# A change to a kernel

A Trainium2 kernel in raw Bass. Each change is traced through the code before it is run; then its result is given, and at the end why.

## The inputs

From the reference program:

~~~python
D_MODEL = 1024
BATCH = 1
SEQ = 1024
DEPTH = 2
DEC_BATCH = 1
DEC_SEQ = 32
PAST_LEN = 1024
CHUNK = 64
Q_BLOCK = 128
N_EVEN = (DEPTH + 1) // 2
N_ODD = DEPTH // 2
MLA_HEADS = 8
MLA_Q_LORA = 256
MLA_KV_LORA = 128
MLA_NOPE = 64
MLA_ROPE = 32
MLA_V = 64
ROPE_THETA = 10000.0
MLA_SCALE = (MLA_NOPE + MLA_ROPE) ** -0.5
SWA_HEADS = 8
SWA_KV_HEADS = 2
SWA_HD = 64
WINDOW = 128
WINDOW_CHUNKS = WINDOW // CHUNK
SWA_SCALE = SWA_HD ** -0.5
DSA_HEADS = 8
DSA_KV_HEADS = 2
DSA_HD = 128
IDX_HEADS = 8
IDX_DIM = 64
TOPK_MAX = 256
DSA_SCALE = DSA_HD ** -0.5
IDX_W_SCALE = (IDX_HEADS * IDX_DIM) ** -0.5
EVEN_IN = MLA_Q_LORA + MLA_KV_LORA + MLA_ROPE + (SWA_HEADS + 2 * SWA_KV_HEADS) * SWA_HD
EVEN_OUT = MLA_HEADS * MLA_V + SWA_HEADS * SWA_HD
ODD_IN = (DSA_HEADS + 2 * DSA_KV_HEADS) * DSA_HD + IDX_HEADS * IDX_DIM + IDX_DIM + IDX_HEADS
ODD_OUT = DSA_HEADS * DSA_HD
D_FF = 2816
CONV_W = 3
REL_BUCKETS = 32
REL_MAX_DIST = 1024
REL_HEADS = 8
LN_EPS = 1e-5
~~~

The reference program's inputs, by name, type and shape:

~~~text
x_prompt: float32 [1, 1024, 1024]
x_sample: float32 [1, 32, 1024]
cache_mla_latent: float32 [1, 1, 1024, 128]
cache_mla_kpe: float32 [1, 1, 1024, 32]
cache_swa_k: float32 [1, 1, 128, 2, 64]
cache_swa_v: float32 [1, 1, 128, 2, 64]
cache_dsa_k: float32 [1, 1, 1024, 2, 128]
cache_dsa_v: float32 [1, 1, 1024, 2, 128]
cache_dsa_idx_k: float32 [1, 1, 1024, 64]
state_ffn_conv: float32 [2, 1, 2, 5632]
c_prompt: float32 [1, 1024]
c_sample: float32 [1, 1024]
rel_bias: float32 [32, 8]
w_ada: float32 [2, 1024, 6144]
b_ada: float32 [2, 6144]
ln_mix_g: float32 [2, 1024]
ln_mix_b: float32 [2, 1024]
ln_ffn_g: float32 [2, 1024]
ln_ffn_b: float32 [2, 1024]
w_in_even: float32 [1, 1024, 1184]
g_q_lora: float32 [1, 256]
g_kv_lora: float32 [1, 128]
w_uq: float32 [1, 256, 768]
w_ukv: float32 [1, 128, 1024]
swa_sinks: float32 [1, 8]
w_out_even: float32 [1, 1024, 1024]
w_in_odd: float32 [1, 1024, 2120]
w_out_odd: float32 [1, 1024, 1024]
ffn_w_in: float32 [2, 1024, 5632]
ffn_conv_w: float32 [2, 3, 5632]
ffn_conv_b: float32 [2, 5632]
ffn_w_out: float32 [2, 2816, 1024]
~~~

## The kernel

This version passes the check below. Parts that the changes do not touch are left out, as marked.

~~~python
from contextlib import ExitStack, contextmanager
import math
import numpy as np
import concourse.bass as bass
from concourse import mybir
F32 = mybir.dt.float32
F32R = mybir.dt.float32r
I32 = mybir.dt.int32
BF16 = mybir.dt.bfloat16
ALU = mybir.AluOpType
ACT = mybir.ActivationFunctionType
AX = mybir.AxisListType
P = 128
D = 1024
KT = D // P
TP, TS = 1024, 32
N = TP + TS
NTOK = 3
HALF = 4
NT = N // NTOK
# ... lines 21 to 25 left out
LN_EPS, RMS_EPS = 1e-5, 1e-6
ALPHA = float(np.float32(4.0 ** 0.25))
FF = 2816
FT = FF // P
HEADS = 8
MLA_SCALE = 96 ** -0.5
SWA_SCALE = 64 ** -0.5
DSA_SCALE = 128 ** -0.5
IDX_W_SCALE = (8 * 64) ** -0.5
TOPK = 256
NKEYS = TP + PAST + TS
SWA_COLS = TP + P + TS
# ... lines 38 to 47 left out
    def link(self, ins, standing=None):
# ... lines 49 to 53 left out
    def wait(self, standing=None):
# ... lines 55 to 58 left out
    def loop(self, rounds, per, first=0):
# ... lines 60 to 66 left out
class Machine:
    def __init__(self, nc, ctx, dram):
        self.nc, self.ctx, self.d, self.held = nc, ctx, dram, []
        sb = self.sb
        self.xT = sb("xT", [P, KT, N])
        self.hT = None
        self.mods = sb("mods", [P, 96, 2])
        self.lnp = sb("lnp", [P, 2, 4, KT])
        self.ones = sb("ones", [P, P])
        self.ident = sb("ident", [P, P])
        self.convp = sb("convp", [P, 2, FT, 8])
        self.convs = sb("convs", [P, 2, FT, 4])
        self.convo = sb("convo", [P, 2, FT, 8])
# ... lines 80 to 82 left out
        self.eps = sb("eps", [P, 1])
        self.fold = sb("fold", [P, KT, 2])
        self.cond = sb("cond", [P, KT, 32])
        self.bada = sb("bada", [P, 96, 2])
        self.pick = sb("pick", [P, 2])
        self.ps = ctx.enter_context(nc.psum_tensor("ps", [P, 8, 512], F32))
        self.biasd = nc.dram_tensor("rel_scratch", [HEADS, COPIES, REL_LEN], F32, kind="Internal").ap()
        self.stored, self.stores = nc.alloc_semaphore(name="outputs_stored"), 0
        self.xsave = nc.dram_tensor("x_scratch", [P, KT, N], F32, kind="Internal").ap()
    def sb(self, name, shape, ctx=None, dtype=F32):
        return (ctx or self.ctx).enter_context(self.nc.sbuf_tensor("t_" + name, shape, dtype))
    def store(self, sp, to, src):
        sp.dma_start(to, src).then_inc(self.stored, 16)
# ... lines 96 to 103 left out
def spread(ap, k):
    return ap.unsqueeze(1).broadcast_to([ap.shape[0], k, ap.shape[1]])
def segments(t):
    out = []
    for s, (a, b) in enumerate(SEQS):
        lo, hi = max(a, t * NT), min(b, (t + 1) * NT)
        if lo < hi:
            out.append((s, lo - t * NT, hi - lo))
    return out
def toeplitz(m, tile, j0, width, rows=P, heads=(0, HEADS)):
# ... lines 114 to 119 left out
def down_stage(m, tag, wd, rhs, layer, part, ctx, restore=False):
    nc, ps = m.nc, m.ps
    raw = m.sb("wdraw" + tag, [P, 2, KT, P], ctx)
    wh = m.sb("wdh" + tag, [P, 2, KT, P], ctx, F32R)
# ... lines 124 to 131 stand in the diff
    ROUNDS = KT // 2
    pieces = [(0, slice(0, HALF)), (0, slice(HALF, KT))] + [(t, slice(0, KT)) for t in range(1, NTOK)]
    with nc.Block() as block:
# ... lines 135 to 146 left out
        def _(pool):
            def high(i, u):
                pool.wait_ge(loaded[u], i * 16 + 16)
                if not isinstance(i, int):
                    pool.wait_ge(S["ready"], i * BANKS + (u - 1) * NTOK)
                    pool.sem_inc(S["turns"], 1)
                nc.gpsimd.tensor_copy(wh[:, u], raw[:, u]).then_inc(S["w_hi"], 1)
# ... lines 154 to 173 left out
        def _(pe):
            def tiles(i, first):
                for u in range(2):
                    pe.wait_ge(S["w_lo"], i * 2 + (u + 1))
                    for t in range(NTOK):
# ... lines 179 to 181 left out
                        for k in range(KT):
                            if first and u == 0 and (k == 0 or t == 0 and k == HALF):
                                pe.wait_ge(S["x_lo"], t + 2 if t else k // HALF + 1)
# ... lines 185 to 188 left out
                        mm.then_inc(S["ready"], 1)
# ... lines 190 to 195 stand in the diff
                dve.wait_ge(S["w_hi"], i * 2 + (u + 1))
                nc.vector.tensor_tensor(wlo[:, u], raw[:, u], wh[:, u].bitcast(F32), ALU.subtract).then_inc(S["w_lo"], 1)
            def tiles(i, last):
                for u in range(2):
                    for t in range(NTOK):
                        bank = u * NTOK + t
                        dve.wait_ge(S["ready"], i * BANKS + (bank + 1))
                        for s, c0, cn in segments(t):
                            x = m.xT[:, bass.ds(i * 2 + u, 1), t * NT + c0:t * NT + c0 + cn] \
                                .rearrange("p a n -> p (a n)")
# ... lines 206 to 211 stand in the diff
                if n in (0, 3):
                    low(0, n // 3)
                cols = slice(t * NT, (t + 1) * NT)
# ... lines 215 to 231 stand in the diff
            self.shift, self.scale = m.mods[:, base:base + KT], m.mods[:, base + KT:base + 2 * KT]
        self.gain, self.bias = m.lnp[:, layer, 2 * part], m.lnp[:, layer, 2 * part + 1]
# ... lines 234 to 260 stand in the diff
                .then_inc(S["folded"], 1)
            pool.wait_ge(S["folded"], 2)
            nc.gpsimd.tensor_tensor(self.shift, self.shift, m.fold[:], ALU.add).then_inc(S["folded"], 1)
            nc.gpsimd.tensor_tensor(self.scale, self.scale, self.gain.unsqueeze(2).broadcast_to(twice), ALU.mult) \
                .then_inc(S["folded"], 1)
            pool.wait_ge(S["folded"], 4)
            nc.gpsimd.tensor_scalar(self.both, self.both, ALPHA, None, ALU.mult).then_inc(S["folded"], 1)
        for tile, _, loaded, high, split_done in self.ahead:
# ... lines 269 to 274 stand in the diff
            sp.dma_start(tile, source).then_inc(loaded, 16)
        if self.final:
            for t in range(NTOK):
                sp.wait_ge(S["y_act"], t + 1)
                sp.dma_start(m.d["yT"][:, 0:self.YSHARE, cols[t]], m.xT[:, 0:self.YSHARE, cols[t]]) \
                    .then_inc(S["stored"], 16)
                sp.wait_ge(S["y_dve"], t + 1)
                sp.dma_start(m.d["yT"][:, self.YSHARE:KT, cols[t]], m.xT[:, self.YSHARE:KT, cols[t]]) \
                    .then_inc(S["stored"], 16)
# ... lines 284 to 371 stand in the diff
            between()
# ... lines 373 to 393 stand in the diff
        norm = Norm(m, layer, part, m.sb(f"rs{layer}{part}", [P, N], c), split, final, ahead)
        with nc.Block() as block:
# ... lines 396 to 401 stand in the diff
            @block.gpsimd
            def _(pool):
                norm.gpsimd(pool)
# ... lines 405 to 413 left out
def row(tile, at):
    if isinstance(at, int):
        return tile[:, at]
    return tile[:, bass.ds(at, 1)].rearrange("p a n -> p (a n)")
# ... lines 418 to 437 left out
        tiles = downs = 0
        for kind, j, n, f in self.items:
# ... lines 440 to 442 left out
def ffn_stage(m, layer, hh, hl, ring, ctx, norm):
    nc, ps, d = m.nc, m.ps, m.d
# ... lines 445 to 448 left out
    UNITS = 2 * NTOK
# ... lines 450 to 453 left out
    raw, wh, wlo, loaded, w_hi = ring
# ... lines 455 to 462 stand in the diff
    def rounds(eng, kind, n, body, uniform, entry=False):
# ... lines 464 to 475 left out
    with nc.Block() as block:
# ... lines 477 to 499 left out
        def _(pool):
            def used(item, r, b):
                kind, j, n, f, tiles, downs = item
# ... lines 503 to 524 left out
                        pool.sem_inc(S["turns"], 1)
                        nc.gpsimd.tensor_copy(wh[:, b, 0:k], raw[:, b, 0:k]).then_inc(S["w_hi"], 1)
# ... lines 527 to 534 left out
                        pool.sem_inc(S["turns"], 1)
# ... lines 536 to 541 left out
        def _(pe):
# ... lines 543 to 555 left out
                                pe.wait_ge(S["w_lo"], tiles + b + 1)
# ... lines 557 to 562 left out
            def entry():
                for unit, bank in enumerate(ENTRY):
                    b, t = divmod(bank, NTOK)
                    if unit < 2:
                        pe.wait_ge(S["w_lo"], b + 1)
                    for half in range(KT // HALF):
                        pe.wait_ge(norm.S["low"], KT // HALF * t + half + 1)
# ... lines 570 to 575 stand in the diff
                    slots = [plan.slot(j + k) for k in range(n)]
                    if kind == "up" and tiles == 0 and isinstance(r, int) and r == 0:
                        return entry()
                    if kind == "down" and f == 3 and isinstance(r, int) and r == 0:
                        return last_part_start(j, n, tiles, slots)
                    for b in range(2):
                        i = tiles + 2 * r + b
                        pe.wait_ge(S["w_lo"], i + 1)
                        for t in range(NTOK):
# ... lines 585 to 596 left out
                            else:
                                ups = plan.starts[f + 1] + 1 if f < 3 else FT
                                if first:
                                    if b == 0 and t == 0:
                                        pe.wait_ge(S["gated"], j + n)
                                    wait(pe, S["u_moved"], (ups - 1) * UNITS + bank + 1)
                                else:
                                    pe.wait_ge(S["added"], downs * (KT * NTOK) + r * UNITS + (bank + 1 - UNITS))
# ... lines 605 to 610 stand in the diff
            act.wait_ge(S["zeroed"], 1)
            for kind, j, n, f, tiles, downs in plan.walk():
                if kind == "down":
                    continue
                def body(r):
                    at = j + r
                    act.wait_ge(S["staged"], at + 1)
                    for unit in range(UNITS):
                        q = ENTRY[unit] if tiles == 0 and isinstance(r, int) else unit
                        half, t = divmod(q, NTOK)
# ... lines 621 to 625 left out
                    act.wait_ge(S["u_moved"], (at + 1) * UNITS)
                    wait(act, S["gated"], at)
                    for half in range(2):
                        nc.scalar.activation(y[:, half], u_[:, half, 0:YW], ACT.Identity,
                                             bias=cp[:, 4 * half + 3:4 * half + 4],
                                             scale=cp[:, 4 * half:4 * half + 1]).then_inc(S["tap0"], 1)
# ... lines 632 to 639 stand in the diff
                rounds(act, kind, n, body, tiles > 0)
        @block.vector
        def _(dve):
            chain = Chain(dve, S["chain"])
            def split_lo(kind, n, i, b):
                k = KT if kind == "up" else n
                dve.wait_ge(S["w_hi"], i + 1)
# ... lines 647 to 653 left out
            for at_item, (kind, j, n, f, tiles, downs) in enumerate(items):
# ... lines 655 to 698 left out
                def down(r):
                    for b in range(2):
                        following(r, b)
                        for t in range(NTOK):
                            bank = b * NTOK + t
                            dve.wait_ge(S["down_ready"], downs * (KT * NTOK) + r * UNITS + (bank + 1))
                            for s, c0, cn in segments(t):
                                cols = slice(t * NT + c0, t * NT + c0 + cn)
                                tile = r * 2 + b
                                if isinstance(r, int):
                                    x, g = m.xT[:, tile, cols], m.mods[:, gate + tile, s:s + 1]
                                else:
                                    x = m.xT[:, bass.ds(tile, 1), cols].rearrange("p a n -> p (a n)")
# ... lines 712 to 721 stand in the diff
                for r in range(lo):
                    body(r)
                if hi > lo:
                    if hi - lo == 1:
                        body(lo)
                    else:
                        with chain.loop(hi, per, lo) as r:
# ... lines 729 to 734 stand in the diff
        self.nk = sum(t[1] for t in key_tiles)
# ... lines 736 to 739 left out
        self.per = 16 if wide else 4
        self.groups = -(-len(key_tiles) // self.per)
        at, self.offsets = 0, []
# ... lines 743 to 754 left out
        self.rows = slice(0, kb.nq)
def attention_stage(m, tag, blocks, kind, q_of, k_of, v_of, dv, rows, out_tile, bias_w=0, bias_of=None,
                    bias_added=None, sink=False, sels=None, out=None, osb=None, unrolled=False, prepare=None, beside=None):
    nc, ps = m.nc, m.ps
# ... lines 759 to 762 left out
    S = {n: m.sem(f"{tag}_{n}") for n in names}
# ... lines 764 to 796 left out
        def slots(eng, p, slot, chain=None, per=0, peel=False):
# ... lines 798 to 826 left out
                    eng.sem_inc(S["turns"], 1)
# ... lines 828 to 965 left out
                def normed(p, t, u):
                    kb, nq, n = p["kb"], p["kb"].nq, count(p, t, u)
                    act.wait_ge(S["o_ready"], n + 1)
                    act.wait_ge(S["inv_ready"], n + 1)
                    cols = bass.ds((t + 4 * u) * dv, dv)
                    nc.scalar.activation(osb[0:nq, p["n"] % 2, cols], ps[0:nq, kb.o_banks[u], 0:dv], ACT.Copy,
                                         scale=stat[0:nq, u, 3:4]).then_inc(S["o_moved"], 1)
# ... lines 973 to 1007 left out
                        dve.sem_inc(S["turns"], 1)
# ... lines 1009 to 1026 left out
                def inverse(p, t, u):
                    nq, n = p["kb"].nq, count(p, t, u)
                    dve.wait_ge(S["p_ready"], n + 1)
                    wait(dve, S["o_moved"], n - 1)
                    if sink:
                        chain.link(nc.vector.tensor_tensor(stat[0:nq, u, 2:3], stat[0:nq, u, 2:3],
                                                           stat[0:nq, u, 4:5], ALU.add))
                    nc.vector.reciprocal(stat[0:nq, u, 3:4], stat[0:nq, u, 2:3]).then_inc(S["inv_ready"], 1)
# ... lines 1035 to 1059 left out
ADA_EARLY, ADA_ALL = 16, 24
# ... lines 1061 to 1064 left out
        mm = nc.tensor.matmul(ps[g:g + 32, bank, :], m.cond[:, k], w[:, j], start=k < 4, stop=k >= 4)
# ... lines 1066 to 1068 left out
        mm = nc.tensor.matmul(ps[:, bank, at + 2 * j:at + 2 * j + 2], row[:, P * j:P * (j + 1)], m.pick[:],
                              start=True, stop=True)
# ... lines 1071 to 1073 left out
    to, bias = m.mods[:, tile:tile + n], m.bada[:, tile:tile + n]
# ... lines 1075 to 1078 left out
    nc, ps = m.nc, m.ps
# ... lines 1080 to 1089 left out
    total = m.sb("swatotal", [P, 2, HEADS], ctx)
    names = ("sunk", "hi", "lo", "cut", "s_ready", "top_ready", "p_ready", "t_ready", "t_moved", "o_ready", "inverted",
             "o_normed", "turned", "out")
    S = {n: m.sem("swa_" + n) for n in names}
# ... lines 1094 to 1107 left out
            nc.gpsimd.tensor_copy(bh[:], btile[:]).then_inc(S["hi"], 1)
# ... lines 1109 to 1224 left out
            def normed(n):
                kb = blocks[n]
                dve.wait_ge(S["p_ready"], 2 * PAIRS * (n + 1))
                nc.vector.reciprocal(total[0:kb.nq, n % 2], total[0:kb.nq, n % 2]).then_inc(S["inverted"], 1)
                dve.wait_ge(S["inverted"], n + 1)
                dve.wait_ge(S["o_ready"], PAIRS * (n + 1))
                if n >= 2:
                    dve.wait_ge(S["turned"], n - 1)
                nc.vector.tensor_tensor(osb[0:kb.nq, n % 2].rearrange("p (h d) -> p h d", h=HEADS),
                                        ps[0:kb.nq, O_BANK + n % 2].rearrange("p (h d) -> p h d", h=HEADS),
                                        total[0:kb.nq, n % 2].unsqueeze(2).broadcast_to([kb.nq, HEADS, 64]),
                                        ALU.mult).then_inc(S["o_normed"], 1)
# ... lines 1237 to 1247 left out
def entry_stage(m, lat, kpe, cq, rope, qs, ks, vs, btile, R):
    nc, d, ps = m.nc, m.d, m.ps
    with ExitStack() as c:
# ... lines 1251 to 1254 left out
        WE_PARTS = ((0, 512), (512, 1024), (1024, EVEN_W))
# ... lines 1256 to 1259 left out
        rows = m.sb("modrows", [P, 2, CW], c)
        sq, rs, rot = qs[:, 0:3], {"nl": qs[:, 3], "nq": qs[:, 2]}, qs[:, 3]
# ... lines 1262 to 1270 left out
        S = {n: m.sem(n) for n in names}
# ... lines 1272 to 1275 left out
        tiles = [("lat", 0, 256), ("cq", 0, 0), ("cq", 1, 128)]
# ... lines 1277 to 1284 left out
        for q, (n, i, c0, t) in enumerate(units):
# ... lines 1286 to 1303 left out
        with nc.Block() as block:
# ... lines 1305 to 1372 left out
                def root(k, name):
                    act.wait_ge(S["inverted"], k + 1)
                    nc.scalar.activation(rs[name], rs[name], ACT.Sqrt).then_inc(S["rooted"], 1)
# ... lines 1376 to 1392 left out
            def _(pe):
# ... lines 1394 to 1414 left out
                def unit(q):
                    name, i, c0, t = units[q]
# ... lines 1417 to 1453 left out
            def _(dve):
# ... lines 1455 to 1459 left out
                nc.vector.tensor_copy(relrow, flat[:, 0:REL_LEN]).then_inc(S["rel_ev"], 1)
                dve.wait_ge(S["par_loaded"], 16 * len(params))
                groups = m.ident[:].rearrange("p (q s) -> p s q", q=4)
                nc.vector.tensor_reduce(m.pick[:], groups[:, 0:2], AX.X, ALU.add).then_inc(S["pick_ready"], 1)
                def turn(n):
                    dve.wait_ge(S["turned"], n + 1)
                    modulation(nc, ps, m, 7, 0, 4 * n, 4).then_inc(S["mods_out"], 1)
                    if n == 3:
# ... lines 1468 to 1474 left out
                def unit(q):
# ... lines 1476 to 1501 left out
                def norm(name, t, q):
# ... lines 1503 to 1516 left out
                def normed(name, roots):
                    dve.wait_ge(S["rooted"], roots)
                    if name == "nl":
                        chain.link(nc.vector.tensor_scalar(m.gq[:, 0:2], m.gq[:, 0:2], MLA_SCALE, None, ALU.mult))
                        for a, b, r0 in ((0, TP, 0), (TP + PAST, NKEYS, TP)):
                            nc.vector.scalar_tensor_tensor(lat[:, a:b], lat[:, a:b], m.gq[:, 2:3],
                                                           rs[name][:, r0:r0 + b - a], ALU.mult, ALU.mult) \
                                .then_inc(S["normed"], 1)
                        return
                    for i in range(2):
                        nc.vector.scalar_tensor_tensor(cq[:, i], cq[:, i], m.gq[:, i:i + 1], rs[name],
                                                       ALU.mult, ALU.mult).then_inc(S["normed"], 1)
# ... lines 1529 to 1536 left out
def sample_stage(m, tag, ctx, out, out_tile, q, keys, values, bm=None, rep=None, up=None, loaded=()):
    nc, ps = m.nc, m.ps
    PER = HEADS // 2
    R = slice(64, 96)
    tiles = [(a, min(P, N - a)) for a in range(0, N, P)]
    chunks = [(a, min(N, a + 512)) for a in range(0, N, 512)]
    groups = [tiles[g:g + 4] for g in range(0, len(tiles), 4)]
# ... lines 1544 to 1557 left out
    S = {n: m.sem(f"{tag}_{n}") for n in names}
# ... lines 1559 to 1708 left out
            ks = m.sb("ks", [P, SWA_COLS], mid)
# ... lines 1710 to 1739 left out
    nc, ps, d = m.nc, m.ps, m.d
    names = ("w_loaded", "q_ready", "q_moved", "q_rot", "chain", "k_ready", "k_moved")
    S = {n: m.sem(f"up_{n}") for n in names}
# ... lines 1743 to 1896 left out
VALUES = 15
ODD_ORDER = (10, 11, 12, 13, 14, VALUES + 1, VALUES, 8, 9, 0, 1, 2, 3, 4, 5, 6, 7)
INDEX_TILES = 5
SEARCH_TILES = INDEX_TILES + 2
# ... lines 1901 to 1910 left out
        self.turns = [slice(1, 3), slice(0, 1)]
        three = [P, len(self.signed)]
        self.sum, self.low, self.offs, self.way, self.stride = (m.sb("sel_" + x, three, ctx)
                                                                for x in ("sum", "low", "offs", "way", "stride"))
        self.base = m.sb("sel_base", [P, 6, len(self.signed)], ctx, I32)
        self.unit = self.base[:, 5].bitcast(F32)
# ... lines 1917 to 1922 left out
STEPS = 32
HALVES = STEPS // 2
# ... lines 1925 to 1948 left out
def odd_tiles(m, norm, wvi, hh, hl, qd, kd, ki, qi, v, wi, raw, sels, spare, find, btile, bias_loaded, out):
    nc, ps, d = m.nc, m.ps, m.d
    with ExitStack() as c:
        wh = m.sb("wo_hi", [P, 2, KT, P], c, F32R)
        wlo = m.sb("wo_lo", [P, 2, KT, P], c, F32R)
        S = {n: m.sem("o_" + n) for n in ("w_hi", "w_lo", "ready", "moved", "c_loaded", "ki_out", "x_saved",
                                          "i_ready", "i_moved", "summed", "chain", "counted", "narrowed",
                                          "quartered", "rowed", "turned", "keyed", "signed", "moved_on", "pchain", "based", "levelled",
                                          "wi_loaded", "wi_ready", "wi_moved")}
# ... lines 1958 to 1962 left out
        rows = ki[:, TP:TP + PAST].rearrange("p (u m) -> p u m", u=2)
# ... lines 1964 to 1983 left out
        VALUE_BLOCKS = tuple(tuple(range(b, min(9, b + 2))) for b in range(0, 9, 2))
        UNITS = NTOK * VALUES + len(VALUE_BLOCKS)
        def base(i):
            return NTOK * i if i <= INDEX_TILES else NTOK * (i - 2) + len(VALUE_BLOCKS)
        def between(g):
            b, r = divmod(g, 11)
            return b if r == 5 and b < 9 else None
        with nc.Block() as block:
            @block.sync
            def _(sp):
                norm.sync(sp)
                for i, j in enumerate(ODD_ORDER):
                    if i >= 2:
                        sp.wait_ge(S["w_lo"], i - 1)
                    source = d["wo"][j] if j < VALUES else d["wov"][:, :, (j - VALUES) * P:(j - VALUES + 1) * P]
                    sp.dma_start(raw[:, i % 2], source).then_inc(loaded[i % 2], 16)
# ... lines 2000 to 2006 stand in the diff
                        sp.dma_start(d["idxT"][:, 0:TP], ki[0:64, 0:TP]).then_inc(S["ki_out"], 16)
                        sp.dma_start(d["idxT"][:, TP:N], ki[0:64, TP + PAST:NKEYS]).then_inc(S["ki_out"], 16)
                    if i == SEARCH_TILES + 1:
                        sp.wait_ge(S["i_ready"], len(units))
                    chunk = i - SEARCH_TILES - 1
                    if not 0 <= chunk < len(late_chunks):
                        continue
                    for q in range(QUARTERS * chunk, QUARTERS * (chunk + 1)):
                        if q >= NB:
                            sp.wait_ge(S["quartered"], q - NB + 1)
                        half = 2 * ADA_EARLY + q // 2
# ... lines 2018 to 2031 left out
            def _(pool):
                chain = Chain(pool, S["pchain"])
                def high(i):
                    pool.wait_ge(loaded[i % 2], 16 * (i // 2 + 1))
                    if i == 2:
                        pool.wait_ge(S["ready"], len(ENTRY) - 1)
                    elif i > 2:
                        pool.wait_ge(S["ready"], base(max(i - 1, SEARCH_TILES) if i >= SEARCH_TILES else i - 1))
                    nc.gpsimd.tensor_copy(wh[:, i % 2], raw[:, i % 2]).then_inc(S["w_hi"], 1)
                def move_on(half, step, g):
                    cols, upto = find.turns[g], len(find.signed) * (HALVES * half + step)
                    pool.wait_ge(S["signed"], upto + (2 if g == 0 else 3))
                    way, low = find.way[:, cols], find.low[:, cols]
# ... lines 2045 to 2047 left out
                    nc.gpsimd.tensor_tensor(low, low, way, ALU.add).then_inc(S["moved_on"], 1)
                    if g and step < HALVES - 1:
                        chain.link(nc.gpsimd.tensor_scalar(find.stride[:], find.stride[:], 0.5, None, ALU.mult))
                for u, s in enumerate(find.signed):
                    chain.issue(nc.gpsimd.memset(find.offs[:, u:u + 1], float(s.kb.nk - 2 * TOPK + 1)))
                chain.issue(nc.gpsimd.memset(find.sum[:], 0.0))
# ... lines 2054 to 2061 stand in the diff
                    for step in range(HALVES):
                        if half and step == 0:
                            pool.wait_ge(S["based"], 2)
                        for g in range(2):
                            move_on(half, step, g)
# ... lines 2067 to 2070 left out
            def _(pe):
                def entry():
                    for n, (i, t) in enumerate(ENTRY):
                        if i == 1 and t == 0:
                            pe.wait_ge(S["w_lo"], 2)
                        if n >= OWN_BANKS:
                            pe.wait_ge(S["moved"], n - OWN_BANKS + 1)
                        for k in range(KT):
                            if i == 0 and k % HALF == 0:
                                pe.wait_ge(norm.S["low"], KT // HALF * t + k // HALF + 1)
                            for q, (w, x) in enumerate(((wh, hh), (wh, hl), (wlo, hh))):
# ... lines 2082 to 2087 stand in the diff
                    pe.wait_ge(S["wi_loaded"], 16)
                    for b in range(first, last):
                        n = P if b < 8 else TS
                        for k in range(KT):
                            mm = nc.tensor.matmul(ps[0:n, WI_BANK, HEADS * b:HEADS * (b + 1)], norm.hT[:, k, b * P:b * P + n],
# ... lines 2093 to 2237 left out
                def low(i):
                    dve.wait_ge(S["w_hi"], i + 1)
                    nc.vector.tensor_tensor(wlo[:, i % 2], raw[:, i % 2], wh[:, i % 2].bitcast(F32), ALU.subtract) \
                        .then_inc(S["w_lo"], 1)
                def sums(s):
                    for h in range(HEADS):
                        heads = place[s.col] * HEADS + h
                        dve.wait_ge(S["i_moved"], through(s, h))
                        w = wi[s.rows, s.kb.q0 // P, h:h + 1]
                        src = relu[heads % RELU][s.rows, 0:s.kb.nk]
                        if h == 0:
                            ins = nc.vector.tensor_scalar(s.score[s.rows], src, w, 0.0, ALU.mult, ALU.add)
                        else:
                            dve.wait_ge(S["summed"], heads)
                            ins = nc.vector.scalar_tensor_tensor(s.score[s.rows], src, w, s.score[s.rows],
                                                                 ALU.mult, ALU.add)
                        ins.then_inc(S["summed"], 1)
                    if not s.kb.sample:
                        dve.wait_ge(S["summed"], (place[s.col] + 1) * HEADS)
                        chain.issue(nc.vector.memset(s.score[0:CHUNK, s.kb.nk - CHUNK:s.kb.nk], NEG))
# ... lines 2258 to 2361 left out
        loaded, w_hi = [m.sem(f"w{layer}_loaded{b}") for b in range(2)], m.sem(f"w{layer}_hi")
# ... lines 2363 to 2365 left out
        norm = Norm(m, layer, 0, rs, split=(hh, hl),
                    ahead=[(raw[:, b], m.d["wfi"][layer, 0, :, b], loaded[b], wh[:, b], w_hi) for b in range(2)])
# ... lines 2368 to 2380 left out
        stored = m.sem("conv_stored")
# ... lines 2382 to 2389 left out
    half = np.arange(16, dtype=np.float32)
    inv = np.power(np.float64(10000.0), -(half / np.float32(16)).astype(np.float64)).astype(np.float32)
# ... lines 2392 to 2404 left out
    rows, cols = w.shape
# ... lines 2406 to 2424 left out
    cols = np.concatenate([np.arange(384), np.arange(928, 1056), qs, np.arange(1056, 1184), kr, np.roll(kr, 16)])
# ... lines 2426 to 2431 left out
    cols = np.concatenate([np.arange(1280), np.arange(2048, 2112), np.arange(2048, 2112), np.arange(1536, 2048)])
# ... lines 2433 to 2467 left out
    both = [slice(0, TP), slice(TP, N)]
    group = [[lat[s][None, None], kpe[s][None, None], swak[n], swav[n], dk[s][None, None], dv[s][None, None],
              di[s][None, None], cv[n]] for n, s in enumerate(both)]
    return tuple(np.ascontiguousarray(x) for x in [y[both[0]][None], y[both[1]][None], *group[0], *group[1]])
~~~

## The check

Each version is built for the chip and then run in the instruction-level simulator with its race detector on. The run must end, and the outputs must be finite and agree with the reference within bounds. A version can fail by a data race, a semaphore race, a deadlock, NaN or inf, wrong values, a read of memory that it has not written, or a refusal by the build. The simulator fills memory that was never written with NaN and refuses most reads of bytes that still belong to an earlier tile.

## Change 1, to the kernel above

~~~diff
--- before.py
+++ after.py
@@ -124,8 +124,10 @@
     wlo = m.sb("wdl" + tag, [P, 2, KT, P], ctx, F32R)
     xh = m.sb("dh" + tag, [P, KT, N], ctx, F32R)
     xl = m.sb("dl" + tag, [P, KT, N], ctx, F32R)
+    tally = m.sb("tally" + tag, [P, N], ctx)
     loaded = [m.sem(f"wd{tag}_loaded{u}") for u in range(2)]
-    names = ("w_hi", "w_lo", "x_hi", "x_lo", "ready", "added", "scaled", "turns", "restored")
+    names = ("w_hi", "w_lo", "x_hi", "x_lo", "ready", "added", "scaled", "turns", "restored", "tallied",
+             "mean")
     S = {n: m.sem(f"down{tag}_{n}") for n in names}
     gate = 48 * layer + 24 * part + 16
     BANKS = 2 * NTOK
@@ -190,6 +192,7 @@
             tiles(0, True)
             with pe.Fori(1, ROUNDS) as i:
                 tiles(i, False)
+            means(m, pe, tally, S["tallied"], S["mean"])
         @block.vector
         def _(dve):
             def low(i, u):
@@ -206,6 +209,10 @@
                             g = m.mods[:, bass.ds(i * 2 + (gate + u), 1), s:s + 1].rearrange("p a n -> p (a n)")
                             ins = nc.vector.scalar_tensor_tensor(x, ps[:, bank, c0:c0 + cn], g, x, ALU.mult, ALU.add)
                         ins.then_inc(S["added"], 1)
+                        dve.wait_ge(S["added"], i * BANKS + (bank + 1))
+                        dve.wait_ge(S["tallied"], i * BANKS + (bank + 1))
+                        total, x = tally[:, t * NT:(t + 1) * NT], row(m.xT, i * 2 + u)[:, t * NT:(t + 1) * NT]
+                        nc.vector.tensor_tensor(total, total, x, ALU.add).then_inc(S["tallied"], 1)
                     if not last:
                         low(i + 1, u)
             for n, (t, ks) in enumerate(pieces):
@@ -215,17 +222,29 @@
                 dve.wait_ge(S["x_hi"], n + 1)
                 nc.vector.tensor_tensor(xl[:, ks, cols], rhs[:, ks, cols], xh[:, ks, cols].bitcast(F32), ALU.subtract) \
                     .then_inc(S["x_lo"], 1)
+            nc.vector.memset(tally[:], 0.0).then_inc(S["tallied"], NTOK)
             dve.wait_ge(S["scaled"], KT)
             with dve.Fori(0, ROUNDS - 1) as i:
                 tiles(i, False)
             tiles(ROUNDS - 1, True)
+            dve.wait_ge(S["mean"], NTOK)
+def means(m, pe, tally, tallied, done):
+    for t in range(NTOK):
+        pe.wait_ge(tallied, NTOK * KT + t + 1)
+        m.nc.tensor.matmul(m.ps[:, Norm.MEAN_BANKS[t], 0:NT], m.ones[:], tally[:, t * NT:(t + 1) * NT],
+                           start=True, stop=True).then_inc(done, 1)
 class Norm:
     YSHARE = 5
+    MEAN_BANKS = (6, 7, 2)
+    HALVES = tuple(slice(HALF * h, HALF * h + HALF) for h in range(KT // HALF))
+    GROUP = 32
+    PART = NT // 4
+    SHARE = (GROUP / D) ** 2
     def __init__(self, m, layer, part, rs, split=None, final=False, ahead=()):
         self.m, self.rs, self.hT, self.split, self.final, self.ahead = m, rs, m.hT, split, final, ahead
         tag = f"{layer}{part}"
-        names = ("folded", "centred", "squared", "summed", "mean", "root", "inv", "normed", "h", "h_last", "hi", "low", "y_act",
-                 "y_dve", "stored")
+        names = ("folded", "centred", "squared", "summed", "root", "inv", "spread", "normed", "h", "h_act", "hi", "hi_pool",
+                 "low", "y_act", "y_dve", "stored")
         self.S = {n: m.sem(f"ln{tag}_{n}") for n in names}
         if not final:
             base = 48 * (layer + part) + 24 * (1 - part)
@@ -234,27 +253,40 @@
         self.both = m.lnp[:, layer, 2 * part:2 * part + 2]
         self.folds = 1 if final else 5
         self.cols = [slice(t * NT, (t + 1) * NT) for t in range(NTOK)]
+    def mean(self, t):
+        return self.m.ps[:, self.MEAN_BANKS[t], 0:NT]
+    def sums(self, t):
+        return self.m.ps[:, NTOK + t, NT:NT + self.PART]
+    def inverse(self, t):
+        return self.rs[:, self.PART * t:self.PART * (t + 1)]
+    def spread_inverse(self, t):
+        return self.m.ps[:, NTOK + t, 0:NT]
+    def total(self, pe, t):
+        m, S, nc = self.m, self.S, self.m.nc
+        for half, ks in enumerate(self.HALVES):
+            pe.wait_ge(S["squared"], 2 * t + half + 1)
+            for k in range(ks.start, ks.stop):
+                for g in range(4):
+                    at = t * NT + self.PART * g
+                    rows = slice(self.GROUP * g, self.GROUP * (g + 1))
+                    mm = nc.tensor.matmul(self.sums(t)[rows], m.ones[:, 0:self.GROUP], self.hT[:, k, at:at + self.PART],
+                                          start=k == 0, stop=k == KT - 1)
+        mm.then_inc(S["summed"], 1)
+    def hand_out(self, pe, t):
+        m, S, nc = self.m, self.S, self.m.nc
+        pe.wait_ge(S["inv"], t + 1)
+        for g in range(4):
+            rows = slice(self.GROUP * g, self.GROUP * (g + 1))
+            mm = nc.tensor.matmul(self.spread_inverse(t)[:, self.PART * g:self.PART * (g + 1)], m.ones[rows],
+                                  self.inverse(t)[rows], start=True, stop=True)
+        mm.then_inc(S["spread"], 1)
     def tensor(self, pe):
-        m, S, cols, nc, ps = self.m, self.S, self.cols, self.m.nc, self.m.ps
-        def mean(t):
-            for k in range(KT):
-                mm = nc.tensor.matmul(ps[:, t, 0:NT], m.ones[:], m.xT[:, k, cols[t]], start=k == 0, stop=k == KT - 1)
-            mm.then_inc(S["mean"], 1)
-        def total(t):
-            pe.wait_ge(S["squared"], t + 1)
-            for k in range(KT):
-                mm = nc.tensor.matmul(ps[:, NTOK + t, 0:NT], m.ones[:], self.hT[:, k, cols[t]],
-                                      start=k == 0, stop=k == KT - 1)
-            mm.then_inc(S["summed"], 1)
-        mean(0)
-        mean(1)
-        total(0)
-        mean(2)
-        total(1)
-        total(2)
-    def gpsimd(self, pool):
+        for t in range(2):
+            self.total(pe, t)
+            self.hand_out(pe, t)
+    def gpsimd(self, pool, between=None):
         m, S, nc = self.m, self.S, self.m.nc
-        nc.gpsimd.memset(m.eps[:], LN_EPS).then_inc(S["folded"], 1)
+        nc.gpsimd.memset(m.eps[:], LN_EPS * self.SHARE).then_inc(S["folded"], 1)
         if not self.final:
             twice = [P, KT, 2]
             nc.gpsimd.tensor_tensor(m.fold[:], self.scale, self.bias.unsqueeze(2).broadcast_to(twice), ALU.mult) \
@@ -269,6 +301,13 @@
             if high is not None:
                 pool.wait_ge(loaded, 16)
                 nc.gpsimd.tensor_copy(high, tile).then_inc(split_done, 1)
+        if between:
+            between()
+        if not self.final:
+            for half, ks in enumerate(self.HALVES):
+                pool.wait_ge(S["h_act"], half + 1)
+                nc.gpsimd.tensor_copy(self.split[0][:, ks, self.cols[1]], self.hT[:, ks, self.cols[1]]) \
+                    .then_inc(S["hi_pool"], 1)
     def sync(self, sp):
         m, S, cols = self.m, self.S, self.cols
         for tile, source, loaded, _, _ in self.ahead:
@@ -284,88 +323,95 @@
             sp.wait_ge(S["stored"], 32 * NTOK)
     def scalar(self, act):
         m, S, cols, nc, ps = self.m, self.S, self.cols, self.m.nc, self.m.ps
-        def square(t):
-            act.wait_ge(S["centred"], t + 1)
-            nc.scalar.activation(self.hT[:, :, cols[t]], m.xT[:, :, cols[t]], ACT.Square).then_inc(S["squared"], 1)
+        def square(t, half):
+            ks = self.HALVES[half]
+            act.wait_ge(S["centred"], 2 * t + half + 1)
+            nc.scalar.activation(self.hT[:, ks, cols[t]], m.xT[:, ks, cols[t]], ACT.Square).then_inc(S["squared"], 1)
         def root(t):
             act.wait_ge(S["summed"], t + 1)
-            nc.scalar.activation(self.rs[:, cols[t]], ps[:, NTOK + t, 0:NT], ACT.Sqrt, bias=m.eps[:]).then_inc(S["root"], 1)
-        def high(t):
-            act.wait_ge(S["normed"], t + 1)
-            if self.final:
-                for k in range(self.YSHARE):
-                    ins = nc.scalar.activation(m.xT[:, k, cols[t]], m.xT[:, k, cols[t]], ACT.Identity,
-                                               bias=self.bias[:, k:k + 1], scale=self.gain[:, k:k + 1])
-                ins.then_inc(S["y_act"], 1)
-                return
-            for k in range(KT):
+            nc.scalar.activation(self.inverse(t), self.sums(t), ACT.Sqrt, bias=m.eps[:], scale=self.SHARE).then_inc(S["root"], 1)
+        def modulated(t, half, to, done):
+            act.wait_ge(S["normed"], 2 * t + half + 1)
+            ks = self.HALVES[half]
+            for k in range(ks.start, ks.stop):
                 for s, c0, cn in segments(t):
                     at = slice(t * NT + c0, t * NT + c0 + cn)
-                    ins = nc.scalar.activation(self.split[0][:, k, at], m.xT[:, k, at], ACT.Identity,
+                    ins = nc.scalar.activation(to[:, k, at], m.xT[:, k, at], ACT.Identity,
                                                bias=self.shift[:, k, s:s + 1], scale=self.scale[:, k, s:s + 1])
-                if k % HALF == HALF - 1:
-                    ins.then_inc(S["hi"], 1)
+            ins.then_inc(S[done], 1)
+        def result(t):
+            act.wait_ge(S["normed"], 2 * t + 2)
+            for k in range(self.YSHARE):
+                ins = nc.scalar.activation(m.xT[:, k, cols[t]], m.xT[:, k, cols[t]], ACT.Identity,
+                                           bias=self.bias[:, k:k + 1], scale=self.gain[:, k:k + 1])
+            ins.then_inc(S["y_act"], 1)
         act.wait_ge(S["folded"], 1)
-        nc.scalar.activation(self.rs[:, 0:1], m.eps[:], ACT.Sqrt)
-        square(0)
-        square(1)
+        nc.scalar.activation(self.rs[:, NTOK * self.PART:NTOK * self.PART + 1], m.eps[:], ACT.Sqrt)
+        square(0, 0)
+        square(0, 1)
+        square(1, 0)
+        root(0)
+        square(1, 1)
         act.wait_ge(S["folded"], self.folds)
-        root(0)
-        high(0)
+        if self.final:
+            result(0)
+            root(1)
+            square(2, 0)
+            square(2, 1)
+            root(2)
+            result(1)
+            result(2)
+            return
+        modulated(0, 0, self.split[0], "hi")
+        modulated(0, 1, self.split[0], "hi")
         root(1)
-        square(2)
+        modulated(1, 0, self.hT, "h_act")
+        modulated(1, 1, self.hT, "h_act")
+        square(2, 0)
+        square(2, 1)
         root(2)
-        high(1)
-        high(2)
+        modulated(2, 0, self.split[0], "hi")
+        modulated(2, 1, self.split[0], "hi")
     def vector(self, dve, between=None):
         m, S, cols, nc, ps = self.m, self.S, self.cols, self.m.nc, self.m.ps
         def centre(t):
-            dve.wait_ge(S["mean"], t + 1)
-            x = m.xT[:, :, cols[t]]
-            nc.vector.tensor_tensor(x, x, spread(ps[:, t, 0:NT], KT), ALU.subtract).then_inc(S["centred"], 1)
+            for ks in self.HALVES:
+                x = m.xT[:, ks, cols[t]]
+                nc.vector.tensor_tensor(x, x, spread(self.mean(t), HALF), ALU.subtract).then_inc(S["centred"], 1)
         def inverse(t):
             dve.wait_ge(S["root"], t + 1)
-            nc.vector.reciprocal(self.rs[:, cols[t]], self.rs[:, cols[t]]).then_inc(S["inv"], 1)
+            nc.vector.reciprocal(self.inverse(t), self.inverse(t)).then_inc(S["inv"], 1)
         def normed(t):
-            dve.wait_ge(S["centred"], t + 1)
-            dve.wait_ge(S["inv"], t + 1)
-            x = m.xT[:, :, cols[t]]
-            nc.vector.tensor_tensor(x, x, spread(self.rs[:, cols[t]], KT), ALU.mult).then_inc(S["normed"], 1)
-        def modulate(t):
-            dve.wait_ge(S["normed"], t + 1)
-            if self.final:
-                for k in range(self.YSHARE, KT):
-                    ins = nc.vector.tensor_scalar(m.xT[:, k, cols[t]], m.xT[:, k, cols[t]], self.gain[:, k:k + 1],
-                                                  self.bias[:, k:k + 1], ALU.mult, ALU.add)
-                ins.then_inc(S["y_dve"], 1)
-                return
-            for k in range(KT):
+            dve.wait_ge(S["centred"], 2 * t + 2)
+            dve.wait_ge(S["squared"], 2 * t + 2)
+            dve.wait_ge(S["spread"], t + 1)
+            for ks in self.HALVES:
+                x = m.xT[:, ks, cols[t]]
+                nc.vector.tensor_tensor(x, x, spread(self.spread_inverse(t), HALF), ALU.mult).then_inc(S["normed"], 1)
+        def modulate(t, half):
+            dve.wait_ge(S["normed"], 2 * t + half + 1)
+            ks = self.HALVES[half]
+            for k in range(ks.start, ks.stop):
                 for s, c0, cn in segments(t):
                     at = slice(t * NT + c0, t * NT + c0 + cn)
                     ins = nc.vector.tensor_scalar(self.hT[:, k, at], m.xT[:, k, at], self.scale[:, k, s:s + 1],
                                                   self.shift[:, k, s:s + 1], ALU.mult, ALU.add)
             ins.then_inc(S["h"], 1)
-        def modulate_by_halves(t):
-            dve.wait_ge(S["normed"], t + 1)
-            for half in range(KT // HALF):
-                for k in range(HALF * half, HALF * half + HALF):
-                    for s, c0, cn in segments(t):
-                        at = slice(t * NT + c0, t * NT + c0 + cn)
-                        ins = nc.vector.tensor_scalar(self.hT[:, k, at], m.xT[:, k, at], self.scale[:, k, s:s + 1],
-                                                      self.shift[:, k, s:s + 1], ALU.mult, ALU.add)
-                ins.then_inc(S["h_last"], 1)
-                low(t, half)
         def low(t, half):
-            if self.final:
-                return
-            if t == NTOK - 1:
-                dve.wait_ge(S["h_last"], half + 1)
+            if t == 1:
+                dve.wait_ge(S["hi_pool"], half + 1)
             else:
-                dve.wait_ge(S["h"], t + 1)
-            dve.wait_ge(S["hi"], KT // HALF * t + half + 1)
-            ks = slice(HALF * half, HALF * half + HALF)
+                dve.wait_ge(S["h"], t + half + 1)
+                dve.wait_ge(S["hi"], t + half + 1)
+            ks = self.HALVES[half]
             nc.vector.tensor_tensor(self.split[1][:, ks, cols[t]], self.hT[:, ks, cols[t]],
                                     self.split[0][:, ks, cols[t]].bitcast(F32), ALU.subtract).then_inc(S["low"], 1)
+        def result(t):
+            dve.wait_ge(S["normed"], 2 * t + 2)
+            for k in range(self.YSHARE, KT):
+                ins = nc.vector.tensor_scalar(m.xT[:, k, cols[t]], m.xT[:, k, cols[t]], self.gain[:, k:k + 1],
+                                              self.bias[:, k:k + 1], ALU.mult, ALU.add)
+            ins.then_inc(S["y_dve"], 1)
         centre(0)
         centre(1)
         if between:
@@ -373,21 +419,28 @@
         dve.wait_ge(S["folded"], self.folds)
         inverse(0)
         normed(0)
-        modulate(0)
-        centre(2)
+        if self.final:
+            result(0)
+            centre(2)
+            for t in (1, 2):
+                inverse(t)
+                normed(t)
+                result(t)
+            return
+        modulate(0, 0)
+        modulate(0, 1)
         low(0, 0)
         low(0, 1)
         inverse(1)
         normed(1)
-        modulate(1)
-        inverse(2)
+        centre(2)
         low(1, 0)
         low(1, 1)
+        inverse(2)
         normed(2)
-        if self.final:
-            modulate(2)
-        else:
-            modulate_by_halves(2)
+        for half in range(2):
+            modulate(2, half)
+            low(2, half)
 def norm_stage(m, layer, part, split=None, final=False, ahead=()):
     nc = m.nc
     with ExitStack() as c:
@@ -396,6 +449,8 @@
             @block.tensor
             def _(pe):
                 norm.tensor(pe)
+                norm.total(pe, 2)
+                norm.hand_out(pe, 2)
             @block.scalar
             def _(act):
                 norm.scalar(act)
@@ -455,8 +510,9 @@
     u_ = m.sb(f"u{layer}", [P, 2, UW], ctx)
     y = m.sb(f"y{layer}", [P, 2, YW], ctx)
     cp = m.sb(f"cp{layer}", [P, 8], ctx)
+    tally = y[:, 0, 0:N]
     names = ("w_lo", "u_ready", "u_moved", "down_ready", "added", "staged", "tap0", "tap2", "silu",
-             "convolved", "gated", "kept", "zeroed", "scaled", "turns", "chain")
+             "convolved", "gated", "kept", "zeroed", "scaled", "turns", "chain", "tallied", "mean")
     S = {n: m.sem(f"ffn{layer}_{n}") for n in names}
     S["w_hi"] = w_hi
     ENTRY = [b * NTOK + t for t in range(NTOK) for b in range(2)]
@@ -570,6 +626,10 @@
                         ks = range(HALF * half, HALF * half + HALF)
                         mm = product(bank, b, hh, hl, slice(t * NT, (t + 1) * NT), range(KT), ks, KT)
                     mm.then_inc(S["u_ready"], 1)
+                    if unit == 1:
+                        norm.total(pe, 2)
+                    if unit == 2:
+                        norm.hand_out(pe, 2)
             norm.tensor(pe)
             for kind, j, n, f, tiles, downs in plan.walk():
                 def body(r):
@@ -605,6 +665,7 @@
                                 mm = product(bank, b, sh, sl, cols, slots, range(n), n)
                                 mm.then_inc(S["down_ready"], 1)
                 rounds(pe, kind, n, body, False, tiles == 0)
+            means(m, pe, tally, S["tallied"], S["mean"])
         @block.scalar
         def _(act):
             norm.scalar(act)
@@ -632,8 +693,7 @@
                     act.wait_ge(S["tap2"], at + 1)
                     nc.scalar.activation(y[:, 1], y[:, 1], ACT.Silu).then_inc(S["silu"], 1)
                     if tiles == 0 and isinstance(r, int):
-                        act.wait_ge(norm.S["h"], NTOK - 1)
-                        act.wait_ge(norm.S["h_last"], KT // HALF)
+                        act.wait_ge(norm.S["h"], 4)
                         for k in range(KT):
                             nc.scalar.activation(m.xT[:, k], m.xT[:, k], ACT.Identity, bias=norm.bias[:, k:k + 1],
                                                  scale=norm.gain[:, k:k + 1]).then_inc(S["scaled"], 1)
@@ -712,10 +772,20 @@
                                     g = m.mods[:, bass.ds(tile + gate, 1), s:s + 1].rearrange("p a n -> p (a n)")
                                 ins = nc.vector.scalar_tensor_tensor(x, ps[:, bank, c0:c0 + cn], g, x, ALU.mult, ALU.add)
                             ins.then_inc(S["added"], 1)
+                            if f < 3:
+                                continue
+                            at = r * UNITS + (bank + 1)
+                            dve.wait_ge(S["added"], downs * (KT * NTOK) + r * UNITS + (bank + 1))
+                            dve.wait_ge(S["tallied"], at)
+                            total, x = tally[:, t * NT:(t + 1) * NT], row(m.xT, r * 2 + b)[:, t * NT:(t + 1) * NT]
+                            nc.vector.tensor_tensor(total, total, x, ALU.add).then_inc(S["tallied"], 1)
                 if kind == "down" and downs == 0:
                     dve.wait_ge(S["scaled"], KT)
                 if kind == "down" and downs:
                     dve.wait_ge(S["added"], downs * KT * NTOK)
+                if kind == "down" and f == 3:
+                    dve.wait_ge(S["gated"], FT)
+                    nc.vector.memset(tally, 0.0).then_inc(S["tallied"], NTOK)
                 body = up if kind == "up" else down
                 per = 4 if kind == "up" else 0
                 lo, hi = (1 if kind == "up" and f == 0 else 0), count - 1
@@ -729,6 +799,7 @@
                             body(r)
                 if hi >= lo:
                     body(hi)
+            dve.wait_ge(S["mean"], NTOK)
 class Keys:
     def __init__(self, q0, nq, key_tiles, sample=False, wide=False):
         self.q0, self.nq, self.tiles = q0, nq, key_tiles
@@ -2000,7 +2071,7 @@
                     if i == 1:
                         sp.dma_start(wvi[:], d["wov"][:, :, 256:VW]).then_inc(S["wi_loaded"], 16)
                     if i == 2:
-                        sp.wait_ge(norm.S["normed"], NTOK)
+                        sp.wait_ge(norm.S["normed"], 2 * NTOK)
                         sp.dma_start(m.xsave, m.xT[:]).then_inc(S["x_saved"], 16)
                     if i == 3:
                         sp.wait_ge(S["moved"], len(ENTRY))
@@ -2054,8 +2125,8 @@
                 chain.issue(nc.gpsimd.memset(find.low[:], 0.5))
                 chain.issue(nc.gpsimd.memset(find.stride[:], -STRIDE))
                 chain.wait()
-                norm.gpsimd(pool)
-                for i in range(SEARCH_TILES + 2):
+                norm.gpsimd(pool, lambda: (high(0), high(1)))
+                for i in range(2, SEARCH_TILES + 2):
                     high(i)
                 late = SEARCH_TILES + 2
                 for half in range(2):
@@ -2082,6 +2153,10 @@
                                 mm = nc.tensor.matmul(ps[:, n % OWN_BANKS, 0:NT], w[:, i, k], x[:, k, t * NT:(t + 1) * NT],
                                                       start=k == q == 0, stop=k == KT - 1 and q == 2)
                         mm.then_inc(S["ready"], 1)
+                        if n == 1:
+                            norm.total(pe, 2)
+                        if n == 2:
+                            norm.hand_out(pe, 2)
                         if i == 1:
                             index_weights(*BLOCKS[t])
                 def index_weights(first, last):
~~~

### Trace

1. Hunks in order.
 - `down_stage`: new SBUF `tally` [128,1056] F32, semaphores `tallied` and `mean`. PE calls `means`; DVE adds each updated x into `tally`.
 - `means`: three matmuls into banks 6, 7, 2.
 - `Norm`: HALVES, `sums` in bank 3+t columns 352..439, `inverse` in `rs[:, 88t:88t+88]`, `spread_inverse` in bank 3+t columns 0..351. `total` and `hand_out` replace the old PE order. eps is scaled by SHARE. Pool takes `between` and the t=1 high copy. ACT and DVE are split by halves.
 - `norm_stage` and both entries: `total(2)`, `hand_out(2)`.
 - `ffn_stage`: `tally = y[:, 0, 0:N]`, memset, adds, `means`; the scaling wait becomes `h` 4.
 - `odd_tiles`: `normed` wait 6; highs 0 and 1 go through `between`.

2. Tally counts in `down_stage`. The memset adds 3. Add number a (from 0) waits for `tallied` a+1; the previous add to the same columns is a-3, whose completion makes 3+(a-2)=a+1. Exact at a=0 (needs 1, has 3), a=10 (needs 11) and a=23 (needs 24). `dve.wait_ge(S["added"], i * BANKS + (bank + 1))` covers x. Final value is 27. `means` waits 24+t+1: 25, 26, 27. The last add for t is a=21+t, giving 25+t. This matches.

3. Is `then_inc(S["tallied"], NTOK)`, an increment of 3 by a compute instruction, legal? The Trainium skill's overview says compute semaphores step by 1, without showing a refusal of larger steps. The printed lines do not settle the builder's answer; this remains a risk.

4. Operands: `row(m.xT, i * 2 + u)` gives an int index or a `ds` slice flattened to [128,1056]; slicing yields [128,352], like `total`. All SBUF, F32, DVE.

5. Does a mean overwrite a bank in use? Down tiles use banks 0 to 5. Bank 2 takes mean(2) at tallied 27, after every DVE read of PSUM. Banks 6 and 7 are outside u*3+t. `dve.wait_ge(S["mean"], NTOK)` puts PE's results before DVE's later `centre`. What the left-out stage glue places between is not printed.

6. FFN tally. Are the bytes of `y[:, 0]` still wanted? `dve.wait_ge(S["gated"], FT)` (22) comes before the memset, and ACT's tap0 writes for the last unit precede its gate. The `continue` restricts adds to f==3, with r=0..3 and at = 6r+bank+1, the same arithmetic as step 2. YW is unprinted; y receives all token columns, so N fits if it spans both sequences.

7. Scale of the inverse. `m.ones` previously gave means directly, so each entry is 1/1024. `sums` holds var in each 32-row group. ACT gives sqrt(SHARE*var + SHARE*eps) = std/32; the reciprocal is 32/std. `hand_out` sums 32 rows of (1/1024)(32/std) = 1/std. Groups: 4×88=352; columns 352+88=440, within 512.

8. Accumulation in `total`: k outside, g inside, four groups open in one bank. Each g owns one quadrant, `self.sums(t)[rows]`. The PSUM page gives a zero region of bank × quadrants written, so the starts do not clear each other. `hand_out` starts clear the bank's bits only after `sums` has been consumed: `inv` follows `root`.

9. `hand_out`: lhsT `m.ones[rows]`, K=32 at partitions 0/32/64/96, four row tiles, all writing bank 3+t over all quadrants, disjoint columns, no wait between. Does that conflict? The Trainium skill's PSUM page says TensorE writes from different row tiles of one tiling mode into one bank × quadrant collide on silicon, at four or more columns. Here there are 88. On hardware this is a genuine danger. The check is the simulator: PE matmuls are one queue, starting and completing in program order, bytes are disjoint, and `spread` is raised by the last. Whether the detector treats row tiles as concurrent is not shown. Left open as the main risk.

10. ACT, DVE, PE cycle for a split norm. DVE centres 0 and 1 (centred 4). ACT squares (0,0),(0,1),(1,0); PE total(0) needs squared 2; root(0); square(1,1). DVE inverse(0) → PE hand_out(0) → normed(0), with squared 2 also waited, so ACT's reads of xT are done. PE total(1) needs squared 4. ACT modulates t=0, root(1); DVE reaches inverse(1) after low(0,1), which needs hi 2: supplied before root(1). Then hand_out(1), normed(1), centre(2); ACT modulates t=1 into hT, squares t=2. PE reaches total(2) after entry unit 1, needing low 2 only. Pool copies on h_act 1 and 2; DVE low(1,*) needs hi_pool 1 and 2. inverse(2) needs root 3, from total(2). Unit 2 needs low 3 and 4, then hand_out(2), normed(2), low 5 and 6. No cycle.

11. hT reuse: `modulated(1, ..., self.hT)` overwrites squares PE read in total(1); normed(1) waits spread 2, raised after total(1). t=0 and t=2 close alike. Counts `t + half + 1` give 1,2 and 3,4 for `h` and `hi`, matching four increments each.

12. FFN entry banks: order 0,3,1,4,2,5. Bank 3 at unit 1 follows low 2, hence normed(0). total(2) takes bank 5. Bank 4 at unit 3 follows low 4. Bank 2 at unit 4 follows squared 6 and thus both halves of centre(2). Bank 5 follows low 6. Scaling by ACT waits h 4 for DVE readers; t=1's reads of xT were ACT's own, and h 4 follows them through h_act and hi_pool.

13. Odd entry: ENTRY and OWN_BANKS are unprinted. Before n=2 PE has waited squared 6, so mean bank 2 is free. Pool issues high(0) and high(1) before waiting for h_act, so DVE's early weight lows are not starved. `normed` 6 is the sixth half.

14. Final norm: ACT result(0), root(1), squares of 2, root(2); DVE result(0), centre(2), inverse(1). root(1) depends on total(1), which needs squared 4, already issued; no cycle. y_act and y_dve each reach 3. Each `result` waits both normed halves.

15. Space: `tally` adds 4224 bytes in `down_stage`; the enclosing total cannot be formed from the printed lines.

16. Weighing: counts, banks and halves agree everywhere printed. The riskiest new access is `hand_out`'s four row tiles in one bank; byte-disjoint columns and the increment on the last matmul close it for data order, though not for a bank-conflict check across row tiles. The increment of 3 and the space follow. The forecast is a pass, with the bank conflict as the likeliest alternative.

Verdict before the run: it passes the check (chance of passing: 62 in 100).

### Result

The version failed with a data race.

~~~text
PsumBankConflict: PSUM bank conflict (core 0): PE WRITE(ps) and the earlier PE WRITE(ps) both use PSUM bank 3, partitions 0-31, and nothing orders them: the earlier instruction is PE instruction #2511 and engine PE is only synchronized with PE instructions through #2510. PSUM collision: two Tensor Engine matmuls from different row tiles (stationary operands at SBUF partitions 0 and 32, tiling mode 32x128) write the same PSUM bank quadrant (partitions 0-127 and 0-127) without ordering. The PE array runs different row tiles of one tiling mode concurrently; on trn2 this is NRT error 1004 (PSUM_COLLISION) at 4 or more fp32 columns per matmul and silently wrong sums at 1-2 columns.
Prior Instruction I-6646 :  PE Matmult wait:S[ln00_inv]>=1 out=[dt.float32@ps_set+1536:[[4096, 128], [1, 88]]] in=[dt.float32@t_rs00_set:[[1056, 32], [1, 88]], dt.float32@t_ones_set:[[128, 32], [1, 128]]] start_tensor_calc=True stop_tensor_calc=True tile_size=(32, 128) tile_position=(0, 0) 
Current Instruction I-6647 :  PE Matmult out=[dt.float32@ps_set+1624:[[4096, 128], [1, 88]]] in=[dt.float32@t_rs00_set+33792:[[1056, 32], [1, 88]], dt.float32@t_ones_set+4096:[[128, 32], [1, 128]]] start_tensor_calc=True stop_tensor_calc=True tile_size=(32, 128) tile_position=(32, 0) 
~~~

## Trying a fix

Step 9 found this: bank 3, rows 0 and 32, tiling mode 32x128, instructions #2511 and I-6647 are `hand_out`'s first two matmuls. Each tile needs a wait on its predecessor's completion. `spread` can count all four, and `normed` must then await four per piece.

~~~diff
--- before.py
+++ after.py
@@ -277,8 +277,10 @@
         pe.wait_ge(S["inv"], t + 1)
         for g in range(4):
+            if g:
+                pe.wait_ge(S["spread"], 4 * t + g)
             rows = slice(self.GROUP * g, self.GROUP * (g + 1))
             mm = nc.tensor.matmul(self.spread_inverse(t)[:, self.PART * g:self.PART * (g + 1)], m.ones[rows],
                                   self.inverse(t)[rows], start=True, stop=True)
-        mm.then_inc(S["spread"], 1)
+            mm.then_inc(S["spread"], 1)
     def tensor(self, pe):
         for t in range(2):
@@ -385,5 +387,5 @@
             dve.wait_ge(S["centred"], 2 * t + 2)
             dve.wait_ge(S["squared"], 2 * t + 2)
-            dve.wait_ge(S["spread"], t + 1)
+            dve.wait_ge(S["spread"], 4 * (t + 1))
             for ks in self.HALVES:
                 x = m.xT[:, ks, cols[t]]
~~~

Within piece t the waits are 4t+1, 4t+2 and 4t+3, each met by the preceding matmul alone, so no two row tiles are in flight together. DVE waits for 4, 8 and 12, and the next piece's first matmul still follows `inv`. No storage is added and no cycle arises. The remaining risk is a fault hidden behind the first, above all in the odd entry, whose banks are left out. A pass is more likely than not. Chance of passing: 73 in 100.

The patched version passed the check.

The pass confirms that the waits on `spread` remove the conflict and that the new counts agree; the patched version was not run on a chip. It cures the fault: every two neighbouring row tiles are now ordered by completion. What it gives up is the overlap of `hand_out`'s four matmuls. No other printed place needs the mend, since `total` and `means` read all 128 rows of `m.ones`. The pass does not prove the other hunks singly.

## Why change 1 failed

The PSUM page of the Trainium skill decides this: different row tiles of one tiling mode may not write one bank × quadrant at once, whatever their columns. Before the change the Norm matmuls took `m.ones[:]`, all 128 rows, so there was one row tile, and DVE read the inverse from `rs` in SBUF. A run on a chip would fail too: the page measures the collision error at four or more fp32 columns.

The trace in hindsight. Step 9 reached the exact place and cited the rule, then set against it that "PE matmuls are one queue, starting and completing in program order, bytes are disjoint", and left it open because the detector's treatment of row tiles was not shown. Step 16 then let "byte-disjoint columns and the increment on the last matmul" close it for data order and forecast a pass. The assumption was that issue order on one engine separates PSUM writes. The rule is about bank and quadrant, not bytes, and exempts nothing on account of the shared queue. `m.ones[rows]` with starts 0, 32, 64 and 96, all targeting `NTOK + t` with no wait, showed the fault before the run.

Step 3 left the `then_inc(S["tallied"], NTOK)` increment open as a risk. The patched version keeps that line, so the check accepts it. Step 8 holds: the `total` groups use K=128 and write separate quadrants, and the patched version keeps them.

To carry over. When matmuls take different row slices of the stationary operand, and so fall in different row tiles, check that no two row tiles of one tiling mode write the same PSUM bank and quadrant without a wait or an explicit drain between them; disjoint columns and shared queue order do not make it safe.
